# A change to a kernel

A Trainium2 kernel in Tile for eight cores. Each change is traced through the code before it is run; then its result is given, and at the end why.

## The reference

~~~python
import math
import jax, jax.numpy as jnp
from jax import lax
import numpy as np
D_MODEL = 1024
BATCH = 1
SEQ = 512
DEPTH = 2
D_MIX = D_MODEL
CONV_DIM = D_MIX // 2
CONV_GROUPS = 8
CONV_WIDTH = 31
GLA_HEADS = 4
GLA_VAL_DIM = D_MIX // 2
GLA_HEAD_V = GLA_VAL_DIM // GLA_HEADS
GLA_KEY_DIM = GLA_VAL_DIM // 2
GLA_HEAD_K = GLA_KEY_DIM // GLA_HEADS
GATE_RANK = 16
GATE_TAU = 16.0
GLA_CHUNK = 64
IN_COLS = 2 * CONV_DIM + 2 * GLA_KEY_DIM + 2 * GLA_VAL_DIM + GATE_RANK
MEM_LEN = 256
X_HEADS = 4
X_HEAD_DIM = D_MODEL // X_HEADS
D_FF = int(math.ceil(8 * D_MODEL / 3 / 256) * 256)
DEEPNORM_ALPHA = (2 * DEPTH) ** 0.25
DEEPNORM_BETA = (8 * DEPTH) ** -0.25
LN_EPS = 1e-5
kernel_name = "hybrid_conv_gla_deepnorm_trunk"
def layer_norm(x, g, b):
    xf = x.astype(jnp.float32)
    mu = jnp.mean(xf, axis=-1, keepdims=True)
    xc = xf - mu
    var = jnp.mean(xc * xc, axis=-1, keepdims=True)
    return (xc * lax.rsqrt(var + LN_EPS) * g.astype(jnp.float32) + b.astype(jnp.float32)).astype(x.dtype)
def rms_norm(x, g):
    xf = x.astype(jnp.float32)
    ms = jnp.mean(xf * xf, axis=-1, keepdims=True)
    return (xf * lax.rsqrt(ms + LN_EPS) * g.astype(jnp.float32)).astype(x.dtype)
def causal_depthwise_conv(u, w, b):
    c = u.shape[-1]
    y = lax.conv_general_dilated(
        u, w[:, None, :].astype(u.dtype), window_strides=(1,),
        padding=[(w.shape[0] - 1, 0)],
        dimension_numbers=("NWC", "WIO", "NWC"),
        feature_group_count=c)
    return y + b
def gla_chunked(q, k, v, log_a):
    out_dtype = v.dtype
    bsz, t, h, dk = q.shape
    dv = v.shape[-1]
    n = t // GLA_CHUNK
    def to_chunks(z):
        return z.astype(jnp.float32).reshape(bsz, n, GLA_CHUNK, h, z.shape[-1]).transpose(0, 3, 1, 2, 4)
    qc = to_chunks(q) * (dk ** -0.5)
    kc, vc, gc = to_chunks(k), to_chunks(v), to_chunks(log_a)
    bcum = jnp.cumsum(gc, axis=3)
    b_last = bcum[:, :, :, -1:, :]
    qe = qc * jnp.exp(bcum)
    ke = kc * jnp.exp(-bcum)
    kd = kc * jnp.exp(b_last - bcum)
    causal = jnp.tril(jnp.ones((GLA_CHUNK, GLA_CHUNK), dtype=bool))
    att = jnp.einsum("bhncd,bhnsd->bhncs", qe, ke)
    att = jnp.where(causal, att, 0.0)
    o_intra = jnp.einsum("bhncs,bhnse->bhnce", att, vc)
    upd = jnp.einsum("bhncd,bhnce->bhnde", kd, vc)
    decay = jnp.exp(b_last[:, :, :, 0, :])
    def step(state, inp):
        dec, u = inp
        return dec[..., None] * state + u, state
    s0 = jnp.zeros((bsz, h, dk, dv), jnp.float32)
    _, s_prev = lax.scan(step, s0, (jnp.moveaxis(decay, 2, 0), jnp.moveaxis(upd, 2, 0)))
    s_prev = jnp.moveaxis(s_prev, 0, 2)
    o_inter = jnp.einsum("bhncd,bhnde->bhnce", qe, s_prev)
    o = (o_intra + o_inter).transpose(0, 2, 3, 1, 4).reshape(bsz, t, h, dv)
    return o.astype(out_dtype)
def hybrid_mixer(h, w_in, w_a2, b_a, conv_w, conv_b, conv_ln_g, conv_ln_b, gla_norm_g, w_out):
    bsz, t, _ = h.shape
    proj = h @ w_in
    cuts = np.cumsum([CONV_DIM, CONV_DIM, GLA_KEY_DIM, GLA_KEY_DIM, GLA_VAL_DIM, GLA_VAL_DIM]).tolist()
    c_a, c_g, q, k, v, r, a_low = jnp.split(proj, cuts, axis=-1)
    u = c_a * jax.nn.sigmoid(c_g)
    u = causal_depthwise_conv(u, conv_w, conv_b)
    u = jax.nn.silu(layer_norm(u, conv_ln_g, conv_ln_b))
    z = a_low @ w_a2 + b_a
    log_a = jax.nn.log_sigmoid(z.astype(jnp.float32)) / GATE_TAU
    heads = lambda y, d: y.reshape(bsz, t, GLA_HEADS, d)
    o = gla_chunked(heads(q, GLA_HEAD_K), heads(k, GLA_HEAD_K), heads(v, GLA_HEAD_V),
                    heads(log_a, GLA_HEAD_K))
    o = rms_norm(o, gla_norm_g) * jax.nn.silu(heads(r, GLA_HEAD_V))
    o = o.reshape(bsz, t, GLA_VAL_DIM)
    return jnp.concatenate([u, o], axis=-1) @ w_out
def memory_cross_attention(x, mem, w_q, w_kv, w_o):
    bsz, t, _ = x.shape
    q = (x @ w_q).reshape(bsz, t, X_HEADS, X_HEAD_DIM)
    kv = mem @ w_kv
    k, v = jnp.split(kv, 2, axis=-1)
    k = k.reshape(bsz, MEM_LEN, X_HEADS, X_HEAD_DIM)
    v = v.reshape(bsz, MEM_LEN, X_HEADS, X_HEAD_DIM)
    s = jnp.einsum("bthd,bmhd->bhtm", q.astype(jnp.float32), k.astype(jnp.float32)) * (X_HEAD_DIM ** -0.5)
    p = jax.nn.softmax(s, axis=-1).astype(v.dtype)
    o = jnp.einsum("bhtm,bmhd->bthd", p, v).reshape(bsz, t, D_MODEL)
    return o @ w_o
def swiglu(x, w_in, w_out):
    g, u = jnp.split(x @ w_in, 2, axis=-1)
    return (jax.nn.silu(g) * u) @ w_out
def setup_float32(seed: int = 0) -> dict:
    key = jax.random.key(0)
    ks = jax.random.split(key, 24)
    nrm = lambda k, shape, scale: jax.random.normal(k, shape, jnp.float32) * scale
    gain = lambda k, shape: 1.0 + nrm(k, shape, 0.02)
    L = DEPTH
    return {
        "x": nrm(ks[0], (BATCH, SEQ, D_MODEL), 1.0),
        "mem": nrm(ks[1], (BATCH, MEM_LEN, D_MODEL), 1.0),
        "ln0_g": gain(ks[2], (D_MODEL,)),
        "ln0_b": nrm(ks[3], (D_MODEL,), 0.02),
        "w_in": nrm(ks[4], (L, D_MODEL, IN_COLS), D_MODEL ** -0.5),
        "w_a2": nrm(ks[5], (L, GATE_RANK, GLA_KEY_DIM), GATE_RANK ** -0.5),
        "b_a": nrm(ks[6], (L, GLA_KEY_DIM), 0.01),
        "conv_w": nrm(ks[7], (L, CONV_WIDTH, CONV_DIM), CONV_WIDTH ** -0.5),
        "conv_b": nrm(ks[8], (L, CONV_DIM), 0.02),
        "conv_ln_g": gain(ks[9], (L, CONV_DIM)),
        "conv_ln_b": nrm(ks[10], (L, CONV_DIM), 0.02),
        "gla_norm_g": gain(ks[11], (L, GLA_HEAD_V)),
        "w_mix_out": nrm(ks[12], (L, D_MIX, D_MODEL), DEEPNORM_BETA * D_MIX ** -0.5),
        "ln1_g": gain(ks[13], (L, D_MODEL)),
        "ln1_b": nrm(ks[14], (L, D_MODEL), 0.02),
        "w_xq": nrm(ks[15], (L, D_MODEL, D_MODEL), D_MODEL ** -0.5),
        "w_xkv": jnp.concatenate([
            nrm(ks[16], (L, D_MODEL, D_MODEL), D_MODEL ** -0.5),
            nrm(jax.random.fold_in(ks[16], 1), (L, D_MODEL, D_MODEL), DEEPNORM_BETA * D_MODEL ** -0.5)], axis=-1),
        "w_xo": nrm(ks[17], (L, D_MODEL, D_MODEL), DEEPNORM_BETA * D_MODEL ** -0.5),
        "ln2_g": gain(ks[18], (L, D_MODEL)),
        "ln2_b": nrm(ks[19], (L, D_MODEL), 0.02),
        "w_ffn_in": nrm(ks[20], (L, D_MODEL, 2 * D_FF), D_MODEL ** -0.5),
        "w_ffn_out": nrm(ks[21], (L, D_FF, D_MODEL), DEEPNORM_BETA * D_FF ** -0.5),
        "ln3_g": gain(ks[22], (L, D_MODEL)),
        "ln3_b": nrm(ks[23], (L, D_MODEL), 0.02),
    }
def reference_float32(x, mem, ln0_g, ln0_b, w_in, w_a2, b_a, conv_w, conv_b, conv_ln_g, conv_ln_b,
              gla_norm_g, w_mix_out, ln1_g, ln1_b, w_xq, w_xkv, w_xo, ln2_g, ln2_b,
              w_ffn_in, w_ffn_out, ln3_g, ln3_b):
    h = layer_norm(x, ln0_g, ln0_b)
    for l in range(DEPTH):
        mix = hybrid_mixer(h, w_in[l], w_a2[l], b_a[l], conv_w[l], conv_b[l], conv_ln_g[l],
                           conv_ln_b[l], gla_norm_g[l], w_mix_out[l])
        h = layer_norm(DEEPNORM_ALPHA * h + mix, ln1_g[l], ln1_b[l])
        xa = memory_cross_attention(h, mem, w_xq[l], w_xkv[l], w_xo[l])
        h = layer_norm(DEEPNORM_ALPHA * h + xa, ln2_g[l], ln2_b[l])
        ff = swiglu(h, w_ffn_in[l], w_ffn_out[l])
        h = layer_norm(DEEPNORM_ALPHA * h + ff, ln3_g[l], ln3_b[l])
    return h
_drawn_inputs = setup_float32
def setup_float32(seed=0):
    import zlib
    import numpy as np
    out = dict(_drawn_inputs(seed))
    spreads = {}
    factors = {'b_a': 8.0, 'conv_b': 6.678, 'conv_ln_g': 24.45, 'conv_ln_b': 24.628, 'gla_norm_g': 21.96}
    for name, (base, spread) in spreads.items():
        noise = np.random.default_rng([zlib.crc32(name.encode()), seed]).standard_normal(out[name].shape)
        drawn = base * np.exp(spread * noise) if base else spread * noise
        out[name] = __import__('jax').numpy.asarray(drawn.astype(out[name].dtype))
    for name, factor in factors.items():
        out[name] = (out[name] * factor).astype(out[name].dtype)
    return out
def setup_inputs():
    return {k: jnp.asarray(v).astype(jnp.bfloat16) for k, v in setup_float32(0).items()}
def reference(**inputs):
    out = reference_float32(**{k: v.astype(jnp.float32) for k, v in inputs.items()})
    return jax.tree.map(lambda v: v.astype(jnp.bfloat16), out)
~~~

## The kernel

This version passes the check below. Parts that the changes do not touch are left out, as marked.

~~~python
from contextlib import ExitStack
import numpy as np
import concourse.bass as bass
import concourse.tile as tile
from concourse import mybir
BF = mybir.dt.bfloat16
F32 = mybir.dt.float32
AF = mybir.ActivationFunctionType
OP = mybir.AluOpType
AX = mybir.AxisListType
G8 = [list(range(8))]
D = 1024
T = 64
KT = 8
L = 2
ALPHA = float((2 * L) ** 0.25)
EPS = 1e-5
TAPS = 31
HALO = 30
FF = 2816
FS = FF // 8
DEPTH = 3
LNEXP = "natural_log_exp_and_others"
SILU = "silu_and_others"
def input_shard_spec():
    eight = ("core_a", "core_b", "hbm")
    return {
        "x": (None, eight, None),
        "w_ffn_out": (None, eight, None),
        "w_xq": (None, None, ("core_a", "core_b")),
        "w_xo": (None, ("core_a", "core_b"), None),
        "mem": (None, "hbm", None),
    }
def kernel(tc, ins, outs):
    nc = tc.nc
    V, S, P, GP = nc.vector, nc.scalar, nc.tensor, nc.gpsimd
# ... lines 37 to 44 left out
    def after(inst, dep, sync):
        cls = mybir.DependencyClass.Sync if sync else mybir.DependencyClass.NoSync
        tc.add_manual_dep(inst.ins, dep.ins.name, mybir.DependencyInfo(cls, mybir.DependencyReason.DATA),
                          reason="order")
    with (
        tc.sbuf_pool(name="wts", bufs=1) as wp,
        tc.sbuf_pool(name="cst", bufs=1) as cp,
        tc.sbuf_pool(name="act", bufs=1) as ap,
        tc.sbuf_pool(name="tmp", bufs=1) as tp,
        tc.psum_pool(name="ps", bufs=8) as pp,
        ExitStack() as stack,
    ):
        stack.enter_context(tc.manual_schedule(engines={mybir.EngineType.PE, mybir.EngineType.Activation,
                                                        mybir.EngineType.DVE, mybir.EngineType.SP}))
        def ps(dtype=F32):
            n = 512 if dtype == F32 else 1024
            return pp.tile([128, n], dtype, tag="ps", name="ps")
        table, act = S.preload_act_table_set, S.activation
        table(LNEXP)
        ident = cp.tile([128, 128], BF, name="ident")
        V.memset(ident[:], 1.0)
        GP.affine_select(ident[:], ident[:], [[-1, 128]], OP.is_equal, 0.0, base=0, channel_multiplier=1)
        ones_d = cp.tile([128, 128], BF, name="ones_d")
        V.memset(ones_d[:], 1.0 / 1024)
        ident2 = cp.tile([128, 64], BF, name="ident2")
        V.memset(ident2[:], 1.0)
        for r in (slice(0, 64), slice(64, 128)):
            GP.affine_select(ident2[r], ident2[r], [[-1, 64]], OP.is_equal, 0.0, base=0, channel_multiplier=1)
        ones_c = cp.tile([128, 128], BF, name="ones_c")
        V.memset(ones_c[:], 1.0 / 512)
        ones_v = cp.tile([128, 128], BF, name="ones_v")
        V.memset(ones_v[:], 1.0 / 128)
        tri = cp.tile([128, 64], F32, name="tri")
        V.memset(tri[:], 1.0)
        for r in (slice(0, 64), slice(64, 128)):
            GP.affine_select(tri[r], tri[r], [[1, 64]], OP.is_ge, 0.0, base=0, channel_multiplier=-1)
        rst = cp.tile([128, 2, 64], F32, name="rst")
        V.memset(rst[:], 1.0)
        V.memset(rst[:, :, 0:1], 0.0)
        zero8 = cp.tile([128, 8], F32, name="zero8")
        V.memset(zero8[:], 0.0)
        one1 = cp.tile([1, 1], F32, name="one1")
        V.memset(one1[:], 1.0)
        wsrc = cp.tile([128, 512], BF, name="wsrc")
        V.memset(wsrc[:], 0.0)
        def warm(n):
            if n:
                o = ps()
                for i in range(n):
                    P.matmul(o[:], ones_d[:], wsrc[:], start=(i == 0), stop=(i == n - 1))
        halves = cp.tile([128, 2], F32, name="halves")
        V.memset(halves[:, 0:1], -0.5)
        V.memset(halves[:, 1:2], 0.5)
        chain = []
        def load(dst, src, gate_on=None):
            i = nc.sync.dma_start(dst, src)
            if gate_on is not None:
                after(i, gate_on, True)
            if len(chain) >= DEPTH:
                after(i, chain[-DEPTH], True)
            chain.append(i)
        xr = tp.tile([64, D], BF, tag="lnd", name="xr")
        nc.sync.dma_start(xr[:], ins["x"][0])
        voff, gate = {}, {}
        rowsA = cp.tile([20, 128], BF, name="rowsA")
# ... lines 110 to 115 left out
        cwr = cp.tile([62, 512], BF, name="cwr")
        nc.scalar.dma_start(cwr[:], ins["conv_w"][:, :, :].rearrange("l w c -> (l w) c"))
        wa2 = cp.tile([16, 2, 256], BF, name="wa2")
        nc.scalar.dma_start(wa2[:], ins["w_a2"][:, :, :].rearrange("l r d -> r l d"))
        rowsB = cp.tile([122, 128], BF, name="rowsB")
        ltm = cp.tile([128, 16], F32, name="ltm")
        def load_rows():
            r0 = 0
            for nm, n in (("conv_b", 8), ("conv_ln_g", 8), ("conv_ln_b", 8), ("gla_norm_g", 2), ("ln1_g", 16),
                          ("ln1_b", 16), ("ln2_g", 16), ("ln2_b", 16), ("ln3_g", 16), ("ln3_b", 16)):
                nc.sync.dma_start(rowsB[r0:r0 + n, :], ins[nm][:, :].flatten().rearrange("(a b) -> a b", b=128))
                voff[nm] = 20 + r0
                r0 += n
            nc.sync.dma_start(ltm[:], lt_table[bass.ds(pid, 1), :, :].rearrange("o p j -> (o p) j"))
        W = {}
        def tile_once(key, shape, tag):
            if key not in W:
                W[key] = wp.tile(shape, BF, tag=tag, name=tag)
            return W[key]
        def q_w_in(l):
            src = ins["w_in"][l].rearrange("(k p) c -> p k c", p=128)
            for a, b in ((512, 1024), (0, 512), (2048, 2576), (1024, 1536), (1536, 2048)):
                for k in (0, 4):
                    yield lambda a=a, b=b, k=k: (tile_once(("in", l), [128, KT, 2576], "w_in")[:, k:k + 4, a:b],
                                                 src[:, k:k + 4, a:b])
        def q_mx(l):
            src = ins["w_mix_out"][l].rearrange("(k p) c -> p k c", p=128)
            for k in range(0, KT, 2):
                yield lambda k=k: (tile_once(("mx", l), [128, KT, D], "mx")[:, k:k + 2, :], src[:, k:k + 2, :])
        def q_att(l):
            hd = (pid // 2) * 256
            src = ins["w_xkv"][l].rearrange("(k p) c -> p k c", p=128)
            def t():
                a = tile_once(("att", l), [128, 8192], "watt")
                W["kvq", l] = a[:, 0:6144].rearrange("p (s k c) -> p s k c", s=3, k=KT)
                W["wo", l] = a[:, 6144:8192].rearrange("p (d c) -> p d c", d=2)
                return W["kvq", l]
            yield lambda: (t()[:, 0], src[:, :, bass.ds(hd, 256)])
            yield lambda: (t()[:, 1], src[:, :, bass.ds(hd + 1024, 256)])
            yield lambda: (t()[:, 2], ins["w_xq"][l].rearrange("(k p) c -> p k c", p=128))
            yield lambda: (W["wo", l], ins["w_xo"][l].rearrange("(d p) c -> p d c", p=128))
        def q_ffn(l):
            src = ins["w_ffn_in"][l].rearrange("(k p) c -> p k c", p=128)
            for k in range(0, KT, 4):
                for gu in range(2):
                    yield lambda k=k, gu=gu: (tile_once(("fi", l), [128, 2, KT, FS], "wfi")[:, gu, k:k + 4, :],
                                              src[:, k:k + 4, bass.ds(pid * FS + gu * FF, FS)])
            t = lambda: tile_once(("fo", l), [128, 3, D], "wfo")
            yield lambda: (t()[:, 0:2, :], ins["w_ffn_out"][l][0:256, :].rearrange("(k p) c -> p k c", p=128))
            yield lambda: (t()[0:96, 2, :], ins["w_ffn_out"][l][256:352, :])
        queue = [*q_mx(0), *q_ffn(0), *q_att(1), *q_w_in(1), *q_mx(1), *q_ffn(1)]
        def flush(n, gate_on=None):
            for _ in range(n):
                load(*queue.pop(0)(), gate_on)
                gate_on = None
        fr = wp.tile([128, KT * 2576], BF, tag="w_in", name="fr")
        w0 = fr[:, 0:3200].rearrange("p (k c) -> p k c", k=KT)
# ... lines 173 to 180 left out
        memr = ap.tile([128, D], BF, tag="payB", name="memr")
        load(memr[:], ins["mem"][0])
        load_rows()
        prm = cp.tile([128, 142], F32, name="prm")
        prb = cp.tile([128, 142], BF, name="prb")
        cwt = cp.tile([128, 4, 62], BF, name="cwt")
        def pvec(nm, l, n, t=None):
            o = voff[nm] + l * n
            return (prm if t is None else t)[:, o:o + n]
        def ln_stats(y, y2, K, ones):
            st, st2 = ps(), ps()
            for k in range(K):
                P.matmul(st[:, 0:T], ones[:], y[:, k, :], start=(k == 0), stop=(k == K - 1))
            for k in range(K):
                P.matmul(st2[:, 0:T], ones[:], y2[:, k, :], start=(k == 0), stop=(k == K - 1))
            m2 = tp.tile([128, T], F32, tag="m2", name="m2")
            S.activation(m2[:], st[:, 0:T], AF.Square)
            return st, st2, m2
        def power(dst, a, half):
            p, n = a.shape
            GP.tensor_tensor(dst, a, halves[0:p, half:half + 1].broadcast_to([p, n]), OP.pow)
        def ln_var(st2, m2):
            var = tp.tile([128, T], F32, tag="var", name="var")
            V.scalar_tensor_tensor(var[:], st2[:, 0:T], EPS, m2[:], OP.add, OP.subtract)
            return var
        def tok(a, n):
            return a.unsqueeze(1).broadcast_to([128, n, T])
        def feat(a, n):
            return a.unsqueeze(2).broadcast_to([128, n, T])
        def layer_norm(y, y2, g, b, dst, fill):
            st, st2, m2 = ln_stats(y, y2, KT, ones_d)
            warm(fill)
            d = tp.tile([128, KT, T], BF, tag="lnd", name="d")
            V.tensor_tensor(d[:], y, tok(st[:, 0:T], KT), OP.subtract)
            var = ln_var(st2, m2)
            rs = tp.tile([128, T], BF, tag="rsb", name="rs")
            power(rs[:], var[:], 0)
            z = tp.tile([128, KT, T], BF, tag="lnz", name="z")
            V.tensor_tensor(z[:], d[:], feat(g, KT), OP.mult)
            for a in (0, 4):
                V.tensor_tensor(z[:, a:a + 4], z[:, a:a + 4], tok(rs[:], 4), OP.mult)
                gate["ln"] = V.tensor_tensor(dst[:, a:a + 4], z[:, a:a + 4], feat(b[:, a:a + 4], 4), OP.add)
        def residual_sum(mm, h):
            y = tp.tile([128, KT, T], BF, tag="y", name="y")
            y2 = tp.tile([128, KT, T], BF, tag="lny2", name="y2")
            for i, o in enumerate(mm):
                s = slice(4 * i, 4 * i + 4)
                V.scalar_tensor_tensor(y[:, s].rearrange("p k t -> p (k t)"), h[:, s].rearrange("p k t -> p (k t)"),
                                       ALPHA, o, OP.mult, OP.add)
                S.activation(y2[:, s].rearrange("p k t -> p (k t)"), y[:, s].rearrange("p k t -> p (k t)"), AF.Square)
            return y, y2
        def residual_norm(mm, h, nm, l, dst, fill):
            y, y2 = residual_sum(mm, h)
            layer_norm(y[:], y2[:], pvec(nm + "_g", l, 8, prb), pvec(nm + "_b", l, 8, prb), dst[:], fill)
        def proj_T(w, x, kh=((0, 1, 2, 3), (4, 5, 6, 7))):
            o = [ps(), ps()]
            for hi, ks in enumerate(kh):
                for b in range(2):
                    for c in range(4):
                        for k in ks:
                            cc = b * 4 + c
                            P.matmul(o[b][:, c * T:(c + 1) * T], w[:, k, cc * 128:(cc + 1) * 128], x[:, k, :],
                                     start=(hi == 0 and c == 0 and k == ks[0]),
                                     stop=(hi == 1 and c == 3 and k == ks[-1]))
            return [o[0][:, 0:256], o[1][:, 0:256]]
        memT = ap.tile([128, KT, 128], BF, name="memT")
        AB, PAY = {}, {}
        def mem_T():
            mt = ps(BF)
            for k in range(KT):
                P.transpose(mt[:, k * 128:(k + 1) * 128], memr[:, k * 128:(k + 1) * 128], ident[:])
            V.tensor_copy(memT[:], mt[:].rearrange("p (k m) -> p k m", k=KT))
        def make_ab(l):
            w, wo = W["kvq", l], W["wo", l]
            A = ap.tile([128, 8, 9 * 128], BF, tag="A", name="A")
            B = ap.tile([128, 8, D], BF, tag="B", name="B")
            AB[l] = A, B
            payA = ap.tile([128, 9, 128], BF, tag="payA", name="payA")
            payB = ap.tile([128, D], BF, tag="payB", name="payB")
            PAY[l] = payA[:].rearrange("p k m -> p (k m)"), payB[:]
            kvt = tp.tile([128, 4, 128], BF, tag="kvt", name="kvt")
            wqT = tp.tile([128, 2, D], BF, tag="big", name="wqT")
            ag = tp.tile([128, KT, 128], BF, tag="qw", name="ag")
# ... lines 264 to 269 left out
            bb = tp.tile([128, KT], BF, tag="bb", name="bb")
            V.tensor_copy(bb[:], pvec("ln1_b", l, 8))
            g16 = tp.tile([128, KT], F32, tag="g16", name="g16")
            V.tensor_scalar(g16[:], pvec("ln1_g", l, 8), 1.0 / 16, None, OP.mult)
            yield
            o = ps()
# ... lines 276 to 289 left out
            bq = tp.tile([128, 2], BF, tag="bq", name="bq")
# ... lines 291 to 303 left out
            for b in range(2):
                V.tensor_tensor(ag[:, 4 * b:4 * b + 4], ao[b][:].rearrange("p (k m) -> p k m", k=4),
                                g16[:, 4 * b:4 * b + 4].unsqueeze(2).broadcast_to([128, 4, 128]), OP.mult)
            yield
            am = ps()
            for k in range(KT):
                P.matmul(am[:, 0:128], ones_d[:], ag[:, k, :], start=(k == 0), stop=(k == KT - 1))
            for dt in range(2):
                P.matmul(pb[0:1, 128:256], bq[:, dt:dt + 1], kvt[:, dt, :], start=(dt == 0), stop=(dt == 1))
            GP.memset(payA[:, 8, :], 0.0)
            V.tensor_tensor(payA[:, 0:8], ag[:], am[:, 0:128].unsqueeze(1).broadcast_to([128, KT, 128]), OP.subtract)
            S.activation(payA[0:1, 8, :], pb[0:1, 128:256], AF.Copy)
            yield
        def send_ab(l, which, behind):
            dst = AB[l][which]
            with tc.collective(replica_groups=G8, shared_outs=[dst[:]], sems=1, stream="AB"[which]) as cc:
                (recv,) = cc.sems
                cc.remote_dma_broadcast_einops(dst[:], PAY[l][which], remote_sem=recv, repeat="R p f -> S p R f")
                after(cc.last_trigger, behind, False)
                cc.wait_inc(recv, 16, acquire=[dst[:]])
        def mixer(l, h):
            w = W.get(("in", l))
# ... lines 326 to 329 left out
            def cols(o, c0):
                for c in range(4):
                    for k in range(KT):
                        P.matmul(o[:, c * T:(c + 1) * T], w[:, k, c0 + c * 128:c0 + (c + 1) * 128], h[:, k, :],
                                 start=(k == 0), stop=(k == KT - 1))
            aT = tp.tile([16, T], BF, tag="aT", name="aT")
            vv = tp.tile([128, 256], BF, tag="vv", name="vv")
            sc = tp.tile([128, 256], F32, tag="sgc", name="sc")
            ue = tp.tile([128, 4, HALO + T], BF, tag="ue", name="ue")
            pay1 = tp.tile([128, 4, HALO], BF, tag="pay1", name="pay1")
            ga = ap.tile([128, 9, 4 * HALO], BF, tag="ga", name="ga")
            GP.memset(ga[:, 0, :], 0.0)
            b3 = ps()
            zp = ps()
            zs = tp.tile([128, 2, T], F32, tag="zs", name="zs")
            za = tp.tile([128, 2, T], F32, tag="za", name="za")
            gg = tp.tile([128, 2, T], F32, tag="gg", name="gg")
            bc = tp.tile([128, 2, T], F32, tag="bc", name="bc")
            pay2 = tp.tile([128, 130], F32, tag="pay2", name="pay2")
            bl = tp.tile([128, 2], F32, tag="bl", name="bl")
            ee = tp.tile([128, 3, 2, T], F32, tag="ee", name="ee")
            def z_gate():
                V.tensor_copy(aT[:], b3[0:16, 0:T])
                for t in range(2):
                    P.matmul(zp[:, t * T:(t + 1) * T], wa2[:, l, t * 128:(t + 1) * 128], aT[:], start=True, stop=True)
            def conv_in(cg, ca, between):
                act(sc[:], cg, AF.Tanh, scale=0.5)
                between()
                V.scalar_tensor_tensor(pay1[:], c4(sc[:])[:, :, T - HALO:], 1.0, c4(ca)[:, :, T - HALO:], OP.add, OP.mult)
                with tc.collective(replica_groups=G8, shared_outs=[ga[:, 1:9, :]], sems=1) as cc:
                    (recv,) = cc.sems
# ... lines 361 to 363 left out
                    cc.wait_inc(recv, 16, acquire=[ga[:, 1:9, :]])
                V.scalar_tensor_tensor(ue[:, :, HALO:], c4(sc[:]), 1.0, c4(ca), OP.add, OP.mult)
                if l == 0:
                    flush(1, ga_sent)
            def gate1():
                V.tensor_tensor(zs[:], r3(zp[:, 0:128]), feat(pvec("b_a", l, 2), 2), OP.add)
                S.activation(za[:], zs[:], AF.Abs)
                if l > 0:
                    table(LNEXP)
                act(za[:], za[:], AF.Exp, scale=-1.0)
                act(za[:], za[:], AF.Ln, bias=1.0)
            def halo():
                V.tensor_copy(ue[:, :, 0:HALO], ga[:, bass.ds(pid, 1), :].rearrange("p o (c t) -> p (o c) t", c=4))
            def gate2(vcopy):
                V.scalar_tensor_tensor(gg[:], zs[:], 0.0, za[:], OP.min, OP.subtract)
                V.tensor_tensor_scan(flat(bc[:]), flat(rst[:]), flat(gg[:]), 0.0, OP.mult, OP.add)
                V.tensor_scalar(bl[:], bc[:, :, T - 1], 1.0 / 16, None, OP.mult)
                for t in range(2):
                    act(ee[:, 2, t, :], bc[:, t, :], AF.Exp, scale=-1.0 / 16, bias=bl[:, t:t + 1])
                vcopy()
                act(ee[:, 0], bc[:], AF.Exp, scale=1.0 / 16)
                act(ee[:, 1], bc[:], AF.Exp, scale=-1.0 / 16)
                act(pay2[:, 128:130], bl[:], AF.Exp)
                table(SILU)
            if l == 0:
                warm(4)
                for k in range(KT):
                    P.matmul(b3[0:16, 0:T], w0[:, k, 384:400], h[:, k, :], start=(k == 0), stop=(k == KT - 1))
                z_gate()
                gate1()
                mem_T()
                gate2(lambda: None)
                diag_tiles(0)
                build_diag(0, (0, 1), GP)
                build_diag(0, (3,), V)
                yield None
                ab = make_ab(0)
                next(ab)
                next(ab)
                gather_front()
                next(ab)
                conv_in(flat(pjt[:, 4:8, :]), flat(pjt[:, 0:4, :]), lambda: None)
                vp = ps(BF)
                for hd in range(4):
                    t, par = divmod(hd, 2)
                    P.transpose(vp[par2[par], t * 128:(t + 1) * 128], pjt[:, 12 + hd, :], ident[:])
                v_src, r_src = vp[:, 0:256], flat(pjt[:, 16:20, :])
                q_src, k_src = pjt[:, 8:10, :], pjt[:, 10:12, :]
                S.activation(vv[:], v_src, AF.Copy)
            else:
# ... lines 414 to 418 left out
                def between():
                    z_gate()
                    gate1()
                conv_in(bcg[:, 0:256], bca[:, 0:256], between)
                cols(bqk, 1024)
                for k in range(KT):
                    wv = w[:, k, 1536:2048].rearrange("p (a q e) -> p q a e", a=2, q=2)
                    for par in range(2):
                        P.matmul(bv[par2[par], 0:256], h[:, k, :], wv[:, par], start=(k == 0), stop=(k == KT - 1))
                v_src, r_src = bv[:, 0:256], br[:, 0:256]
                q_src, k_src = r3(bqk[:, 0:128]), r3(bqk[:, 128:256])
                gate2(lambda: S.activation(vv[:], v_src, AF.Copy))
            qe = tp.tile([128, 2, T], BF, tag="qe", name="qe")
            ke = tp.tile([128, 2, T], BF, tag="ke", name="ke")
            kd = tp.tile([128, 2, T], BF, tag="kd", name="kd")
# ... lines 434 to 437 left out
            def conv(a, e):
                for i in range(a, e):
                    c, j = divmod(i, TAPS)
                    P.matmul(cv[:, c * T:(c + 1) * T], dgs[l, c][:, j, :], ue[:, c, j:j + T],
                             start=(j == 0), stop=(j == TAPS - 1))
# ... lines 443 to 451 left out
            kt = tp.tile([128, 128], BF, tag="kt", name="kt")
# ... lines 453 to 465 left out
            gs = ap.tile([128, 8, 130], F32, tag="rcv", name="gs")
# ... lines 467 to 469 left out
                sent = cc.last_trigger
                cc.wait_inc(recv, 16, acquire=[gs[:]])
            if l == 0:
                halo()
            am = tp.tile([128, 2, T], BF, tag="am", name="am")
            V.tensor_tensor(am[:], r3(at[:, 0:128]), tri[:].unsqueeze(1).broadcast_to([128, 2, T]), OP.mult)
            rg = tp.tile([128, 256], BF, tag="rg", name="rg")
            if l == 0:
                act(rg[:], r_src, AF.Silu)
                flush(1, sent)
                for _ in ab:
                    pass
                send_ab(0, 0, sent)
                send_ab(0, 1, sent)
                conv(0, 124)
            else:
                send_ab(1, 1, sent)
                flush(6, sent)
                conv(47, 124)
            bm = tp.tile([128, 2, 8], F32, tag="bm", name="bm")
            lt2 = ltm[:, 8:15].unsqueeze(1).broadcast_to([128, 2, 7])
            dd = tp.tile([128, 2, 8], F32, tag="dd", name="dd")
            pr = tp.tile([128, 2, 8], F32, tag="pr", name="pr")
            cy = tp.tile([128, 4, T], BF, tag="cy", name="cy")
            cy2 = tp.tile([128, 4, T], BF, tag="cy2", name="cy2")
            V.memset(dd[:, :, 0:1], 0.0)
            V.scalar_tensor_tensor(dd[:, :, 1:8], gs[:, 7:0:-1, 128:130].rearrange("p j a -> p a j"), -1.0,
                                   lt2, OP.add, OP.mult)
            V.tensor_scalar(dd[:], dd[:], 1.0, None, OP.add)
            for a in range(2):
                V.tensor_tensor_scan(pr[:, a, :], dd[:, a, :], zero8[:], 1.0, OP.mult, OP.add)
            V.tensor_tensor(bm[:], pr[:], ltm[:, 0:8].unsqueeze(1).broadcast_to([128, 2, 8]), OP.mult)
            gy = V.tensor_tensor(cy[:], c4(cv[:, 0:256]), feat(pvec("conv_b", l, 4), 4), OP.add)
            if l == 0:
                flush(6, gy)
            S.activation(cy2[:], cy[:], AF.Square)
            qw = tp.tile([128, 2, 8, T], BF, tag="qw", name="qw")
            def make_qw(t):
                V.tensor_tensor(qw[:, t], tok(qe[:, t, :], 8), feat(bm[:, t, :], 8), OP.mult)
            make_qw(0)
            st, st2, m2 = ln_stats(cy, cy2, 4, ones_c)
            if l > 0:
                cols(br, 2048)
                act(rg[:], r_src, AF.Silu)
            gsb = gs[:, :, 0:128].bitcast(BF)
            oos = [ps(), ps()]
            def inter(t):
                for j in range(9):
                    for par, r in enumerate(par2):
                        sl = oos[par][:, t * T:(t + 1) * T]
                        if j == 0:
                            P.matmul(sl, vv[r, t * 128:(t + 1) * 128], am[r, t, :], start=True, stop=False)
                        else:
                            P.matmul(sl, gsb[r, 8 - j, t * 128:(t + 1) * 128], qw[r, t, j - 1, :],
                                     start=False, stop=(j == 8))
            inter(0)
            cn = tp.tile([128, 4, T], F32, tag="cn", name="cn")
            V.tensor_tensor(cn[:], cy[:], tok(st[:, 0:T], 4), OP.subtract)
            var = ln_var(st2, m2)
            rs = tp.tile([128, T], F32, tag="rs", name="rs")
            power(rs[:], var[:], 0)
            make_qw(1)
            inter(1)
            V.tensor_tensor(cn[:], cn[:], feat(pvec("conv_ln_g", l, 4), 4), OP.mult)
            V.tensor_tensor(cn[:], cn[:], tok(rs[:], 4), OP.mult)
            V.tensor_tensor(cn[:], cn[:], feat(pvec("conv_ln_b", l, 4), 4), OP.add)
            mixT = tp.tile([128, 8, T], BF, tag="mixT", name="mixT")
            o2 = tp.tile([128, 4, T], BF, tag="o2", name="o2")
            for par in range(2):
                S.activation(o2[:, par::2, :], r3(oos[par][:, 0:128]), AF.Square)
            act(mixT[:, 0:4, :], cn[:], AF.Silu)
            table(LNEXP)
            og = tp.tile([128, 4, T], F32, tag="og", name="og")
            for par in range(2):
                V.scalar_tensor_tensor(og[:, par::2, :], r3(oos[par][:, 0:128]), pvec("gla_norm_g", l, 1),
                                       c4(rg[:])[:, par::2, :], OP.mult, OP.mult)
            ms = ps()
            P.matmul(ms[:, 0:256], ones_v[:], flat(o2[:]), start=True, stop=True)
            warm(4)
            lvr = tp.tile([128, 256], F32, tag="lvr", name="lvr")
            V.tensor_scalar(lvr[:], ms[:, 0:256], EPS, None, OP.add)
            power(lvr[:], lvr[:], 0)
            V.tensor_tensor(mixT[:, 4:8, :], og[:], c4(lvr[:]), OP.mult)
            mm = proj_T(W["mx", l], mixT, ((4, 5, 6, 7), (0, 1, 2, 3)))
            yield residual_sum(mm, h)
        def attention(l, y, y2, A, B):
            mx = tp.tile([128, 2], F32, tag="mx", name="mx")
            pe = tp.tile([128, 2, 256], BF, tag="pe", name="pe")
            sm = tp.tile([128, 2], F32, tag="sm", name="sm")
            dr = tp.tile([128, 2, 128], BF, tag="dr", name="dr")
            pT = tp.tile([128, 2, 2, 128], BF, tag="pT", name="pT")
            sc = [ps(), ps()]
            halfs = (slice(0, 64), slice(64, 128))
            def scores(a):
                for k in range(KT):
                    for half in range(2):
                        r = 4 * half + 2 * a
                        P.matmul(sc[a][halfs[half], 0:256], y[:, k, :], A[:, r:r + 2, k * 128:(k + 1) * 128],
                                 start=(k == 0), stop=False)
            scores(0)
            st, st2, m2 = ln_stats(y, y2, KT, ones_d)
            scores(1)
            var = ln_var(st2, m2)
            sd = tp.tile([1, T], BF, tag="sd", name="sd")
            rs = tp.tile([128, T], F32, tag="rs", name="rs")
            power(rs[:], var[:], 0)
            power(sd[:], var[0:1, :], 1)
            d = tp.tile([128, KT, T], F32, tag="lnd", name="d")
            V.tensor_tensor(d[:], y[:], tok(st[:, 0:T], KT), OP.subtract)
            for a in range(2):
                for half in range(2):
                    r = 4 * half + 2 * a
                    P.matmul(sc[a][halfs[half], 0:256], sd[:], A[0:1, r:r + 2, 1024:1152], start=False, stop=True)
            lc = ps()
            for half in range(2):
                P.matmul(lc[halfs[half], 0:1], rs[0:1, :], one1[:], start=True, stop=True)
            warm(6)
            rc = tp.tile([128, 1], F32, tag="rc", name="rc")
            for a in range(2):
                V.tensor_reduce(mx[:, a:a + 1], sc[a][:, 0:256], AX.X, OP.max)
                if a == 0:
                    V.tensor_copy(rc[:], lc[:, 0:1])
                V.tensor_scalar(mx[:, a:a + 1], mx[:, a:a + 1], rc[:], -1.0, OP.mult, OP.mult)
                act(pe[:, a, :], sc[a][:, 0:256], AF.Exp, scale=rc[:], bias=mx[:, a:a + 1], accum_out=sm[:, a:a + 1])
            for a in range(2):
                V.reciprocal(sm[:, a:a + 1], sm[:, a:a + 1])
                V.tensor_scalar(dr[:, a, :], ident[:], sm[:, a:a + 1], None, OP.mult)
                tq = ps()
                for i in range(2):
# ... lines 599 to 601 left out
            h1 = ap.tile([128, KT, T], BF, tag="h1", name="h1")
            V.tensor_tensor(d[:], d[:], feat(pvec("ln1_g", l, 8), KT), OP.mult)
            V.tensor_tensor(d[:], d[:], tok(rs[:], KT), OP.mult)
            V.tensor_tensor(h1[:], d[:], feat(pvec("ln1_b", l, 8), KT), OP.add)
            xo = [ps(), ps()]
            for a in range(2):
                for b in range(2):
                    for c in range(4):
                        for half in range(2):
                            for i in range(2):
                                k = 4 * half + 2 * a + i
                                c0 = (4 * b + c) * 128
                                P.matmul(xo[b][:, c * T:(c + 1) * T], B[:, k, c0:c0 + 128],
                                         pT[:, a, i, halfs[half]], start=(a == 0 and c == 0 and half == 0 and i == 0),
                                         stop=(a == 1 and c == 3 and half == 1 and i == 1))
            h2 = ap.tile([128, KT, T], BF, tag="h2", name="h2")
            residual_norm([xo[0][:, 0:256], xo[1][:, 0:256]], h1, "ln2", l, h2, 10)
            return h2
        HT = ((0, 128), (128, 128), (256, 96))
        def ffn(l, h2, mid, stack2):
            hf = ap.tile([128, 2, 8, 256], BF, tag="hf", name="hf")
# ... lines 623 to 628 left out
            rcv = ap.tile([128, 2, 8, 256], BF, tag="rcv", name="rcv")
# ... lines 630 to 638 left out
            def step():
                if l == 0:
                    i = next(steps, 9)
                    if i < 5:
                        next(mid)
                    if i == 5:
                        cc.remote_dma_broadcast_einops(AB[1][0][:], PAY[1][0], remote_sem=cc.sems[2],
                                                       repeat="R p f -> S p R f")
            hv = hf[:].rearrange("p b r (k t) -> p b r k t", k=4)
            wi, wo = W["fi", l], W["fo", l]
            hidb = tp.tile([128, 4, 512], BF, tag="big", name="hid")
            hid = hidb[:, 0:3]
            for i, (c0, n) in enumerate(HT):
# ... lines 652 to 658 left out
                sg = tp.tile([128, 512], BF, tag="sg", name="sg")
# ... lines 660 to 663 left out
            snd = ap.tile([128, 2, 8, 4, T], BF, tag="hf", name="snd")
# ... lines 665 to 691 left out
            h3 = ap.tile([128, KT, T], BF, tag="h", name="h")
            residual_norm([acc[0][:, 0:256], acc[1][:, 0:256]], h2, "ln3", l, h3, 10 if l + 1 < L else 0)
            return h3
        front = {}
        dgs = {}
        def diag_tiles(l):
            if l == 0:
                hi = fr[:, 10112:10112 + 2 * TAPS * 128]
            else:
                hi = wp.tile([128, 8192], BF, tag="watt", name="dh")[:, 0:2 * TAPS * 128]
            lo = wp.tile([128, 2 * TAPS * 128], BF, tag="dg", name="dg")
            for c in range(4):
                dgs[l, c] = (lo, hi)[c // 2][:, c % 2 * TAPS * 128:(c % 2 + 1) * TAPS * 128].rearrange(
                    "p (j q) -> p j q", j=TAPS)
        def build_diag(l, cs, eng, dep=None):
            for c in cs:
                step = 4 if eng is GP else 8
                for t0 in range(0, TAPS, step):
                    n = min(step, TAPS - t0)
                    dst = dgs[l, c][:, t0:t0 + n, :]
                    src = cwt[:, c, l * TAPS + t0:l * TAPS + t0 + n].unsqueeze(2).broadcast_to([128, n, 128])
                    if eng is GP:
                        i = GP.affine_select(dst, src, [[0, n], [-1, 128]], OP.is_equal, 0.0, base=0,
                                             channel_multiplier=1)
                    else:
                        i = V.tensor_tensor(dst, ident[:].unsqueeze(1).broadcast_to([128, n, 128]), src, OP.mult)
                    if dep is not None:
                        after(i, dep, True)
        pvA = ps(BF)
# ... lines 721 to 723 left out
        warm(4)
        zt = tp.tile([64, D], BF, tag="qw", name="zt")
        sq = tp.tile([128, D], F32, tag="big", name="sq")
        s1 = cp.tile([64, 4], F32, name="s1")
        mu, sq_, nm, rs0 = (s1[:, j:j + 1] for j in range(4))
        S.activation(sq[0:64, :], xr[:], AF.Square, accum_out=sq_)
        V.tensor_scalar(zt[:], xr[:], 1.0 / 1024, 0.0, OP.mult, OP.add, accum_out=mu)
        V.tensor_tensor(nm, mu, mu, OP.mult)
        V.scalar_tensor_tensor(sq_, sq_, 1.0 / 1024, nm, OP.mult, OP.subtract)
        V.tensor_scalar(sq_, sq_, EPS, None, OP.add)
        power(rs0, sq_, 0)
        V.tensor_scalar(zt[:], xr[:], mu, rs0, OP.subtract, OP.mult)
        pvB = ps(BF)
        for c in range(4):
            P.transpose(pvB[:, 62 * c:62 * (c + 1)], cwr[:, c * 128:(c + 1) * 128], ident[0:62, 0:62])
        S.activation(cwt[:].rearrange("p c w -> p (c w)"), pvB[:, 0:248], AF.Copy, scale=0.5)
        h = ap.tile([128, KT, T], BF, tag="h", name="h")
        xt = [ps(BF), ps(BF)]
        for b in range(2):
            for k in range(4):
                P.transpose(xt[b][:, k * T:(k + 1) * T], zt[:, (4 * b + k) * 128:(4 * b + k + 1) * 128], ident[0:64, 0:64])
        for b in range(2):
            sl = slice(4 * b, 4 * b + 4)
            V.tensor_tensor(h[:, sl], xt[b][:, 0:256].rearrange("p (k t) -> p k t", k=4),
                            feat(pvec("ln0_g", 0, 8)[:, sl], 4), OP.mult)
            h0 = V.tensor_tensor(h[:, sl], h[:, sl], feat(pvec("ln0_b", 0, 8, prb)[:, sl], 4), OP.add)
        for i, q in enumerate(q_att(0)):
            load(*q(), h0 if i == 0 else None)
        hg = ap.tile([128, 8, 512], BF, tag="hf", name="hg")
        with tc.collective(replica_groups=G8, shared_outs=[hg[:]], sems=1) as cc:
# ... lines 754 to 772 left out
        rx0 = ap.tile([128, 8, 3 * T], BF, tag="rcv", name="rx0")
        with tc.collective(replica_groups=G8, shared_outs=[rx0[:]], sems=1) as cc:
# ... lines 775 to 778 left out
            cc.wait_inc(recv, 16, acquire=[rx0[:]])
        build_diag(0, (2,), GP, ev0)
        flush(2, rx_sent)
        def gather_front():
            dst = pjt.rearrange("p (q j) t -> p q j t", j=5)
            src = rx0[:].rearrange("p (q e) (j t) -> p q e j t", e=2, j=3)
            V.tensor_copy(dst[:, :, 0:2, :], src[:, :, 0, 0:2, :])
            S.activation(dst[:, :, 3:5, :], src[:, :, 1, 0:2, :], AF.Copy)
            V.tensor_copy(dst[0:64, :, 2, :], src[0:64, :, 0, 2, :])
            V.tensor_copy(dst[64:128, :, 2, :], src[64:128, :, 1, 2, :])
            front["pj"] = pjt
        pvC = ps(BF)
# ... lines 791 to 793 left out
        def finish(g):
            r = None
            for r in g:
                pass
            return r
# ... lines 799 to 810 left out
        fo = ap.tile([128, D], BF, tag="payB", name="fo")
        ff = ap.tile([64, 2, 8, 512], BF, tag="A", name="ff")
# ... lines 813 to 829 left out
~~~

## The check

Each version is built for the chip and then run in the instruction-level simulator with its race detector on. The run must end, and the outputs must be finite and agree with the reference within bounds. A version can fail by a data race, a semaphore race, a deadlock, NaN or inf, wrong values, a read of memory that it has not written, or a refusal by the build. The simulator fills memory that was never written with NaN and refuses most reads of bytes that still belong to an earlier tile. Tile gives a tile its slot at its first write; tiles of one tag take their slots in the order in which the code first writes them, while other ready work may be reordered; a deadlock over slots is found when the kernel is built.

## Change 1, to the kernel above

~~~diff
--- before.py
+++ after.py
@@ -92,9 +92,8 @@
                 o = ps()
                 for i in range(n):
                     P.matmul(o[:], ones_d[:], wsrc[:], start=(i == 0), stop=(i == n - 1))
-        halves = cp.tile([128, 2], F32, name="halves")
-        V.memset(halves[:, 0:1], -0.5)
-        V.memset(halves[:, 1:2], 0.5)
+        epsb = cp.tile([128, 1], F32, name="epsb")
+        V.memset(epsb[:], EPS)
         chain = []
         def load(dst, src, gate_on=None):
             i = nc.sync.dma_start(dst, src)
@@ -196,13 +195,12 @@
             m2 = tp.tile([128, T], F32, tag="m2", name="m2")
             S.activation(m2[:], st[:, 0:T], AF.Square)
             return st, st2, m2
-        def power(dst, a, half):
-            p, n = a.shape
-            GP.tensor_tensor(dst, a, halves[0:p, half:half + 1].broadcast_to([p, n]), OP.pow)
         def ln_var(st2, m2):
             var = tp.tile([128, T], F32, tag="var", name="var")
-            V.scalar_tensor_tensor(var[:], st2[:, 0:T], EPS, m2[:], OP.add, OP.subtract)
-            return var
+            V.tensor_tensor(var[:], st2[:, 0:T], m2[:], OP.subtract)
+            lv = tp.tile([128, T], F32, tag="lv", name="lv")
+            act(lv[:], var[:], AF.Ln, bias=epsb[:])
+            return lv
         def tok(a, n):
             return a.unsqueeze(1).broadcast_to([128, n, T])
         def feat(a, n):
@@ -212,9 +210,9 @@
             warm(fill)
             d = tp.tile([128, KT, T], BF, tag="lnd", name="d")
             V.tensor_tensor(d[:], y, tok(st[:, 0:T], KT), OP.subtract)
-            var = ln_var(st2, m2)
+            lv = ln_var(st2, m2)
             rs = tp.tile([128, T], BF, tag="rsb", name="rs")
-            power(rs[:], var[:], 0)
+            act(rs[:], lv[:], AF.Exp, scale=-0.5)
             z = tp.tile([128, KT, T], BF, tag="lnz", name="z")
             V.tensor_tensor(z[:], d[:], feat(g, KT), OP.mult)
             for a in (0, 4):
@@ -348,6 +346,9 @@
             pay2 = tp.tile([128, 130], F32, tag="pay2", name="pay2")
             bl = tp.tile([128, 2], F32, tag="bl", name="bl")
             ee = tp.tile([128, 3, 2, T], F32, tag="ee", name="ee")
+            def silu_div(dst, x, e):
+                V.tensor_scalar(e, e, 1.0, None, OP.add)
+                V.tensor_tensor(dst, x, e, OP.divide)
             def z_gate():
                 V.tensor_copy(aT[:], b3[0:16, 0:T])
                 for t in range(2):
@@ -384,7 +385,8 @@
                 act(ee[:, 0], bc[:], AF.Exp, scale=1.0 / 16)
                 act(ee[:, 1], bc[:], AF.Exp, scale=-1.0 / 16)
                 act(pay2[:, 128:130], bl[:], AF.Exp)
-                table(SILU)
+                if l == 0:
+                    table(SILU)
             if l == 0:
                 warm(4)
                 for k in range(KT):
@@ -476,6 +478,7 @@
             rg = tp.tile([128, 256], BF, tag="rg", name="rg")
             if l == 0:
                 act(rg[:], r_src, AF.Silu)
+                table(LNEXP)
                 flush(1, sent)
                 for _ in ab:
                     pass
@@ -510,7 +513,8 @@
             st, st2, m2 = ln_stats(cy, cy2, 4, ones_c)
             if l > 0:
                 cols(br, 2048)
-                act(rg[:], r_src, AF.Silu)
+                sr = tp.tile([128, 256], F32, tag="sgr", name="sr")
+                act(sr[:], r_src, AF.Exp, scale=-1.0)
             gsb = gs[:, :, 0:128].bitcast(BF)
             oos = [ps(), ps()]
             def inter(t):
@@ -525,9 +529,9 @@
             inter(0)
             cn = tp.tile([128, 4, T], F32, tag="cn", name="cn")
             V.tensor_tensor(cn[:], cy[:], tok(st[:, 0:T], 4), OP.subtract)
-            var = ln_var(st2, m2)
+            lv = ln_var(st2, m2)
             rs = tp.tile([128, T], F32, tag="rs", name="rs")
-            power(rs[:], var[:], 0)
+            act(rs[:], lv[:], AF.Exp, scale=-0.5)
             make_qw(1)
             inter(1)
             V.tensor_tensor(cn[:], cn[:], feat(pvec("conv_ln_g", l, 4), 4), OP.mult)
@@ -537,8 +541,10 @@
             o2 = tp.tile([128, 4, T], BF, tag="o2", name="o2")
             for par in range(2):
                 S.activation(o2[:, par::2, :], r3(oos[par][:, 0:128]), AF.Square)
-            act(mixT[:, 0:4, :], cn[:], AF.Silu)
-            table(LNEXP)
+            sn = tp.tile([128, 4, T], F32, tag="sgc", name="sn")
+            act(sn[:], cn[:], AF.Exp, scale=-1.0)
+            if l > 0:
+                silu_div(rg[:], r_src, sr[:])
             og = tp.tile([128, 4, T], F32, tag="og", name="og")
             for par in range(2):
                 V.scalar_tensor_tensor(og[:, par::2, :], r3(oos[par][:, 0:128]), pvec("gla_norm_g", l, 1),
@@ -547,10 +553,11 @@
             P.matmul(ms[:, 0:256], ones_v[:], flat(o2[:]), start=True, stop=True)
             warm(4)
             lvr = tp.tile([128, 256], F32, tag="lvr", name="lvr")
-            V.tensor_scalar(lvr[:], ms[:, 0:256], EPS, None, OP.add)
-            power(lvr[:], lvr[:], 0)
+            act(lvr[:], ms[:, 0:256], AF.Ln, bias=epsb[:])
+            act(lvr[:], lvr[:], AF.Exp, scale=-0.5)
+            silu_div(mixT[:, 0:4, :], cn[:], sn[:])
             V.tensor_tensor(mixT[:, 4:8, :], og[:], c4(lvr[:]), OP.mult)
-            mm = proj_T(W["mx", l], mixT, ((4, 5, 6, 7), (0, 1, 2, 3)))
+            mm = proj_T(W["mx", l], mixT)
             yield residual_sum(mm, h)
         def attention(l, y, y2, A, B):
             mx = tp.tile([128, 2], F32, tag="mx", name="mx")
@@ -569,11 +576,11 @@
             scores(0)
             st, st2, m2 = ln_stats(y, y2, KT, ones_d)
             scores(1)
-            var = ln_var(st2, m2)
+            lv = ln_var(st2, m2)
             sd = tp.tile([1, T], BF, tag="sd", name="sd")
             rs = tp.tile([128, T], F32, tag="rs", name="rs")
-            power(rs[:], var[:], 0)
-            power(sd[:], var[0:1, :], 1)
+            act(sd[:], lv[0:1, :], AF.Exp, scale=0.5)
+            act(rs[:], lv[:], AF.Exp, scale=-0.5)
             d = tp.tile([128, KT, T], F32, tag="lnd", name="d")
             V.tensor_tensor(d[:], y[:], tok(st[:, 0:T], KT), OP.subtract)
             for a in range(2):
@@ -730,8 +737,8 @@
         V.tensor_scalar(zt[:], xr[:], 1.0 / 1024, 0.0, OP.mult, OP.add, accum_out=mu)
         V.tensor_tensor(nm, mu, mu, OP.mult)
         V.scalar_tensor_tensor(sq_, sq_, 1.0 / 1024, nm, OP.mult, OP.subtract)
-        V.tensor_scalar(sq_, sq_, EPS, None, OP.add)
-        power(rs0, sq_, 0)
+        act(sq_, sq_, AF.Ln, bias=epsb[0:64])
+        act(rs0, sq_, AF.Exp, scale=-0.5)
         V.tensor_scalar(zt[:], xr[:], mu, rs0, OP.subtract, OP.mult)
         pvB = ps(BF)
         for c in range(4):
~~~

### Trace

1. Hunks in order:
 - `halves` is replaced by `epsb` [128,1] F32, filled with EPS.
 - `power` (GpSimd) is removed. `ln_var` becomes a subtraction plus ACT Ln into a new tile `lv` (tag "lv", 256 B).
 - `layer_norm` makes `rs` by ACT Exp, scale -0.5.
 - `silu_div(dst, x, e)` is added: e+1, then x divided by e.
 - `gate2` loads SILU only for l == 0; LNEXP is loaded after the layer 0 `rg`.
 - Layer 1 `rg`: Exp(-r) into `sr` (tag "sgr", 1 KiB), division later.
 - The mixer's `rs` comes from Exp. `sn` (tag "sgc") holds Exp(-cn), and the Silu of `cn` becomes `silu_div`.
 - `lvr` goes through Ln and Exp. `proj_T` takes its default k order.
 - Attention's `sd` and `rs`, and the first norm's `rs0`, go through Ln and Exp.

2. New names. Who writes `epsb`? `V.memset(epsb[:], EPS)` precedes every reader, and Tile tracks the dependency. The slice `epsb[0:64]` matches `sq_`, [64,1]. `lv` is written on all 128 partitions before `lv[0:1, :]` is read. `sr` and `sn` are fully written by their Exp. Each printed call of `power` is replaced; the omitted lines cannot be checked for others. These reads close.

3. Tables. Is Ln or Exp ever issued under SILU? The kernel opens with `table(LNEXP)`, so the first norm is covered. In layer 0, `gate2` loads SILU; `conv_in` runs Tanh and `act(rg[:], r_src, AF.Silu)` follows, then `table(LNEXP)`. The next transcendental is the Ln in `ln_var`, behind that load on the in-order ACT queue. In layer 1 `gate1` loads LNEXP and nothing printed replaces it before the mixer ends. The old code also left the mixer with LNEXP active, so the state passed to attention is unchanged. The Trainium skill's ScalarE page puts exp and ln in `natural_log_exp_and_others` and makes Square and Copy filler functions. This closes for the printed lines.

4. Operands. `V.tensor_tensor(var[:], st2[:, 0:T], m2[:], OP.subtract)` has one PSUM input and one SBUF input. `silu_div(rg[:], r_src, sr[:])` likewise reads `br` from PSUM and `sr` from SBUF. The page on the Vector engine lists a hardware divide in the ALU. Shapes are [128,256] for rg and [128,4,64] for mixT, cn and sn. No printed rule is broken.

5. Slots. `sn` takes tag "sgc" from `sc`, both 1024 B. The last printed reader of `sc` is the `ue` instruction in `conv_in`, well before `sn` is written and not dependent on it. Layer 1's `sc` waits for the layer 0 `silu_div`, which precedes it on DVE. For PSUM, `br` in layer 1 now lives until its division. Its first write in `cols(br, 2048)` comes after st and st2. After it come only oos[0] and oos[1] before the division in code order; `ms` follows. cv, st, st2, br, oos[0], oos[1] make six of eight, and cv is already read by `gy`. No later bank is needed to release `br`.

6. Queue order. Layer 1 ACT: m2, sr, lv, rs, o2, sn, lvr. DVE: qw0, cn subtraction, var, qw1, scaling by g, scaling by rs, bias, silu_div for rg, og, silu_div for mixT. ACT's lv waits for var; DVE's scaling by rs waits for ACT's rs, which needs only lv. o2 waits for `inter(1)`, which waits for qw1, ahead of the scaling by rs. sn waits for the bias add. lvr waits for `ms`, which needs o2. mixT's division needs sn. No cycle. In attention, lv needs var and m2, then sd and rs follow; the PE's later `sd` matmul waits for sd. No cycle there either.

7. Range of the logarithms. Could Ln see zero or less? var is a mean square minus a squared mean, of order one for these rows, plus EPS through the bias. ms is a mean of squares, nonnegative, and EPS is added. Exp(±0.5·ln) remains moderate. Safe.

8. Range of `act(sr[:], r_src, AF.Exp, scale=-1.0)`. r is a projection of a normalized h by weights of spread 1/sqrt(1024), so its values are of order one. Values near ±6 give Exp about 400. Finite.

9. Range of `act(sn[:], cn[:], AF.Exp, scale=-1.0)`. Is `cn` of order one as well? It has been multiplied by `conv_ln_g`, and the setup scales that by 24.45, so the gain is about 24.45. The bias has spread 0.02·24.628, about 0.49. fp32 exp overflows above 88.7, that is for cn below -88.7, or a normalized value near -3.63. For roughly normal values, one tail beyond 3.63 has probability about 1.4e-4. A layer has 512 tokens × 512 channels = 262144 values, giving some 37 such elements; the products of Gaussian and sigmoid before the convolution hardly thin that tail. At -4, cn is -98 and e^98 is about 3.6e42, above 3.4e38. So `sn` receives +inf in both layers. The old `AF.Silu` never formed this exponential.

10. What follows the inf? `silu_div` forms inf + 1 = inf, then -98/inf = -0, close to the true silu. The value in mixT is finite and right, so the final output need not show it. The intermediate tile `sn`, however, holds inf, an infinity on the way. The Trainium skill does not say whether the ACT table saturates finitely at this end; it gives +Inf input to +Inf for exp. An fp32 exponential of 98 has no finite true value.

11. The k order in `proj_T`: start at hi 0, c 0, k 0; stop at hi 1, c 3, k 7. Every k is covered and each bank has one start. Closed.

12. Weighing. Order, slots, tables and operands close on the printed lines. The one definite hazard is the overflow of Exp(-cn) under a gain of 24.45, met first in layer 0 on every schedule. Its effect on the output is benign, so a pass remains possible if infinities within are tolerated. The forecast is a non-finite value met at `sn`.

Verdict before the run: it produces NaN or inf (chance of passing: 30 in 100).

### Result

The version produced NaN or inf.

~~~text
concourse.bass_interp.WorkerFailure: Worker process crashed during simulation: 1 (exit code 1), 2 (exit code 1), 3 (exit code 1), 4 (exit code 1), 5 (exit code 1), 6 (exit code 1), 7 (exit code 1), 8 (exit code 1)
Worker 1 raised bass_rust.NonfiniteError: dt.float32@cn_735_set:[[256, 128], [1, 256]]_acted has 24 nonfinite elements, 0.0732421875%
(The other workers' errors are in this exception's `raised`, and on stderr.)
~~~

## Trying a fix

Step 9 found this overflow. The message's float32 tile `cn_735`, marked `_acted`, is the output of `act(sn[:], cn[:], AF.Exp, scale=-1.0)`; 24 of 128 × 256 elements are the 0.0732421875%. Bounding `cn` below before both uses keeps the exponential and changes silu negligibly.

~~~diff
--- before.py
+++ after.py
@@ -538,4 +538,5 @@
             V.tensor_tensor(cn[:], cn[:], tok(rs[:], 4), OP.mult)
             V.tensor_tensor(cn[:], cn[:], feat(pvec("conv_ln_b", l, 4), 4), OP.add)
+            V.tensor_scalar(cn[:], cn[:], -80.0, None, OP.max)
             mixT = tp.tile([128, 8, T], BF, tag="mixT", name="mixT")
             o2 = tp.tile([128, 4, T], BF, tag="o2", name="o2")
~~~

With `cn` at least -80, `sn` is at most about 5.5e34, and the quotient there is about -1.4e-33 where the true silu is also nearly zero. Both layers use this line. No tile or bank is added; the extra DVE instruction precedes its two readers, so no wait cycle appears. `sr` stays moderate. The remaining risk is a later fault in layer 1 or attention that the early stop hid. Chance of passing: 87 in 100.

The patched version stopped with an error in the simulator.

~~~text
concourse.bass_interp.WorkerFailure: Worker process crashed during simulation: 1 (exit code 1), 2 (exit code 1), 3 (exit code 1), 4 (exit code 1), 6 (exit code 1), 7 (exit code 1)
Worker 1 raised NotImplementedError: DVE TensorTensor wait:S[DVE_88]>=71 out=[dt.bfloat16@mixT_766_set:[[512, 128], [1, 256]]] in=[dt.float32@cn_735_set:[[256, 128], [1, 256]], dt.float32@sn_770_set:[[256, 128], [1, 256]]] op=AluOpType.divide  update:S[DVE_88]++1 layer=timed_kernel: divide has no VectorE implementation on trn2 (neuron-cc rejects it); use GpSimd
(The other workers' errors are in this exception's `raised`, and on stderr.)
~~~

### A second try, on top of the first

The first fault is gone: `sn_770` is now an input of the division, so its Exp passed the finite test. The stop hid a second fault of change 1. The message names a DVE TensorTensor with `AluOpType.divide`, output bfloat16 `mixT_766`, inputs float32 `cn_735` and `sn_770`: that is `V.tensor_tensor(dst, x, e, OP.divide)` in `silu_div`, called as `silu_div(mixT[:, 0:4, :], cn[:], sn[:])`. The message says that divide has no VectorE implementation on trn2. Step 4 took a divide in the ALU for support of this instruction. The message names GpSimd, but layer 1 also passes `r_src`, which lies in PSUM, and the Trainium skill's PSUM page bars GpSimd from it. `V.reciprocal`, already used on `sm`, then a multiply serve both calls from one place.

~~~diff
--- before.py
+++ after.py
@@ -349,5 +349,6 @@
             def silu_div(dst, x, e):
                 V.tensor_scalar(e, e, 1.0, None, OP.add)
-                V.tensor_tensor(dst, x, e, OP.divide)
+                V.reciprocal(e, e)
+                V.tensor_tensor(dst, x, e, OP.mult)
             def z_gate():
                 V.tensor_copy(aT[:], b3[0:16, 0:T])
~~~

Both `silu_div` calls lose the refused op, and no printed line keeps `OP.divide`. The reciprocal runs in place on float32 `sn` or `sr`, whose values are at least 1; the smallest result, about 1.8e-35, is still a normal float32. The multiply keeps one PSUM input at most. No tile, bank or cross-engine wait is added. What remains unrun is the rest of layer 0, attention and layer 1. Chance of passing: 86 in 100.

The patched version passed the check.

The run bears out both mends together: bounded `cn`, and reciprocal with multiply. It was not run on a chip. The second hunk removes the refused divide. The bound on `cn` removes the infinity that the simulator rejects, though by arithmetic that infinity would have ended as a harmless zero in `mixT`. Together they keep the exp-based silu and add no cross-engine wait. It gives up only `cn` values below -80, whose silu is practically zero. Clamping into `sn` would leave `cn` whole. `sr` stays unbounded, so its safety rests on the size of `r_src`. The bound alone did not pass, and the second hunk was not run alone. The first try placed the remaining risk in layer 1 or attention, but the hidden fault was the division that follows `sn` in the same mixer.

## Why change 1 failed

Two rules decide the case, and both come from the runs. The simulator rejects a nonfinite activation result even where a later instruction would make it harmless. A VectorE `tensor_tensor` cannot take `OP.divide` on trn2.

Before the change, `AF.Silu` made the gated values in one activation and the norms used `OP.pow` on GpSimd. The printed lines formed neither exp(-cn) nor a VectorE divide.

On a chip the infinity alone would be benign by arithmetic: inf + 1 stays inf, and a finite `cn` over it is -0, close to the true silu. No chip run shows this. The divide is another matter: by the second message, neuron-cc rejects it.

The trace in hindsight. Step 9 decided the first fault, with the right tile and threshold. Its 37 elements over a layer are about 4.6 per core, against 24 on worker 1, so that core's tail is heavier than the estimate; the conclusion only grows stronger. The first result settles step 10's doubt for the simulator: Exp did not saturate to a finite value.

Step 4 closed too early with "No printed rule is broken", and step 12's "one definite hazard" missed the divide. The Trainium skill's page on the Vector engine places the divide operations under `Reciprocal`, which is no evidence that `tensor_tensor` takes them. The second run showed that it does not.

Two side remarks are wrong and bear on neither failure. Step 3 puts Square among the filler functions, but the list on the ScalarE page names relu, copy, identity and abs. Step 5 says that the layer 0 `silu_div` precedes layer 1's `sc` on DVE, but `sc` is first written by the Tanh on ACT, so that wait crosses engines.

Step 8's range for `sr` agrees with the passing run, which left `sr` unclamped. Steps 2, 3 and 5 rested partly on left-out lines.

To carry over. When a fused Silu is rewritten as x / (1 + exp(-x)), multiply the gains in the setup through to the most negative x and compare with 88.7. A later division that turns inf into zero does not satisfy the simulator's check on the activation's own result. Check too that the engine has the operation in that instruction: a reciprocal on VectorE is no proof of a two-tensor divide.
